# A change to a kernel

A Trainium2 kernel in Tile. Each change is traced through the code before it is run; then its result is given, and at the end why.

## The inputs

From the reference program:

~~~python
D_MODEL = 1024
BATCH = 1
SEQ = 2048
DEPTH = 1
DEC_BATCH = 1
DEC_SEQ = 32
PAST_LEN = 256
CHUNK = 64
Q_BLOCK = 128
MIX_WIDTH = D_MODEL
A_WIDTH = MIX_WIDTH // 2
B_WIDTH = MIX_WIDTH - A_WIDTH
A_HEADS = 4
A_DK = A_WIDTH // A_HEADS
A_DV = A_WIDTH // A_HEADS
B_HEADS = 8
B_DH = B_WIDTH // B_HEADS
D_FF = 4 * D_MODEL
EPS = 1e-6
SPLITS = [A_WIDTH, 2 * A_WIDTH, 3 * A_WIDTH, 4 * A_WIDTH,
          4 * A_WIDTH + B_WIDTH, 4 * A_WIDTH + 2 * B_WIDTH, 4 * A_WIDTH + 3 * B_WIDTH]
IN_COLS = 4 * A_WIDTH + 3 * B_WIDTH + B_HEADS
kernel_name = 'hymba_hgrn2_fox_streaming_step'
_drawn_inputs = setup_inputs
def setup_inputs(seed: int = 0) -> dict:
    key = jax.random.key(seed)
    ks = jax.random.split(key, 20)
    nrm = jax.random.normal
    f32 = jnp.float32
    return {
        'x_prompt': nrm(ks[0], (BATCH, SEQ, D_MODEL), f32),
        'x_sample': nrm(ks[1], (DEC_BATCH, DEC_SEQ, D_MODEL), f32),
        'cache_fox_k': nrm(ks[2], (DEPTH, DEC_BATCH, PAST_LEN, B_HEADS, B_DH), f32),
        'cache_fox_v': nrm(ks[3], (DEPTH, DEC_BATCH, PAST_LEN, B_HEADS, B_DH), f32),
        'cache_fox_logf': jax.nn.log_sigmoid(2.0 + nrm(ks[4], (DEPTH, DEC_BATCH, PAST_LEN, B_HEADS), f32)),
        'state_hgrn': 0.5 * nrm(ks[5], (DEPTH, DEC_BATCH, A_HEADS, A_DK, A_DV), f32),
        'norm1': 1.0 + 0.05 * nrm(ks[6], (DEPTH, D_MODEL), f32),
        'w_in': nrm(ks[7], (DEPTH, D_MODEL, IN_COLS), f32) * D_MODEL ** -0.5,
        'b_fox_f': 2.0 + 0.1 * nrm(ks[8], (DEPTH, B_HEADS), f32),
        'q_norm_gain': 1.0 + 0.05 * nrm(ks[9], (DEPTH, B_DH), f32),
        'k_norm_gain': 1.0 + 0.05 * nrm(ks[10], (DEPTH, B_DH), f32),
        'hgrn_lb_logits': 0.1 * nrm(ks[11], (DEPTH + 1, A_WIDTH), f32),
        'hgrn_out_norm': 1.0 + 0.05 * nrm(ks[12], (DEPTH, A_WIDTH), f32),
        'w_out': nrm(ks[13], (DEPTH, MIX_WIDTH, D_MODEL), f32) * MIX_WIDTH ** -0.5,
        'norm2': 1.0 + 0.05 * nrm(ks[14], (DEPTH, D_MODEL), f32),
        'w_up': nrm(ks[15], (DEPTH, D_MODEL, D_FF), f32) * D_MODEL ** -0.5,
        'w_down': nrm(ks[16], (DEPTH, D_FF, D_MODEL), f32) * D_FF ** -0.5,
    }
def setup_inputs(seed=0):
    import zlib
    import numpy as np
    out = dict(_drawn_inputs(seed))
    spreads = {}
    factors = {'cache_fox_logf': 2.709, 'q_norm_gain': 4.83, 'hgrn_out_norm': 2.832}
    for name, (base, spread) in spreads.items():
        noise = np.random.default_rng([zlib.crc32(name.encode()), seed]).standard_normal(out[name].shape)
        drawn = base * np.exp(spread * noise) if base else spread * noise
        out[name] = __import__('jax').numpy.asarray(drawn.astype(out[name].dtype))
    for name, factor in factors.items():
        out[name] = (out[name] * factor).astype(out[name].dtype)
    return out
~~~

## The kernel

This version passes the check below. Parts that the changes do not touch are left out, as marked.

~~~python
import heapq
from contextlib import ExitStack
import concourse.bass as bass
import concourse.tile as tile
from concourse import mybir
from concourse.masks import make_identity
from concourse._compat import with_exitstack
F32 = mybir.dt.float32
F32R = mybir.dt.float32r
BF16 = mybir.dt.bfloat16
U32 = mybir.dt.uint32
AF = mybir.ActivationFunctionType
ALU = mybir.AluOpType
AX = mybir.AxisListType
PSUM = bass.MemoryType.PSUM
DRAM = bass.MemoryType.DRAM
P = 128
D = 1024
KT = D // P
T = 2048
TS = 32
PAST = 256
NK = PAST + TS
HB = 8
DH = 64
HA = 4
CH = 64
FF = 4096
EPS = 1e-6
NEG = -1.0e30
SQ = 2
QN = [544 if q == SQ else 512 for q in range(4)]
QCH = [[(0, 272), (272, 272)] if q == SQ else [(0, 512)] for q in range(4)]
QT = [[(0, 128), (128, 128), (256, 128), (384, 128)] + ([(512, 32)] if q == SQ else []) for q in range(4)]
class Flow:
    def __init__(self):
        self.t = 0.0
        self.n = 0
        self.q = []
    def spawn(self, gen, lat=0.0):
        self.n += 1
        heapq.heappush(self.q, (self.t + lat, self.n, gen))
    def step(self):
        due, n, gen = heapq.heappop(self.q)
        self.t = max(self.t, due)
        lat = next(gen, None)
        if lat is not None:
            heapq.heappush(self.q, (self.t + lat, n, gen))
    def pump(self):
        while self.q and self.q[0][0] <= self.t:
            self.step()
    def until(self, cond):
        while not cond():
            self.step()
    def dense(self, *gens):
        for g in gens:
            for _ in g:
                self.pump()
# ... lines 59 to 66 left out
):
# ... lines 68 to 70 left out
    KLAT, QLAT, HLAT, SL = 9.0, 8.0, 7.0, 4.5
    BLAT, TLAT, MLAT = 7.5, 1.2, 4.0
    PACE = [2.0, 2.0, 2.6, 3.5]
    AT = 9
    def mm(out, lhsT, rhs, start, stop):
        n = rhs.free_size()
        if rhs.dtype == F32:
            flow.t += max(n, 32) * 4 * 0.00042
        else:
            flow.t += n * 0.00042 if n >= 256 else 0.213
        pe.matmul(out, lhsT, rhs, start=start, stop=stop)
    def tp(out, in_, idn):
        flow.t += 0.109
        pe.transpose(out, in_, idn)
# ... lines 85 to 93 left out
    dram = ctx.enter_context(tc.tile_pool(name="dram", bufs=1, space=DRAM))
    const = ctx.enter_context(tc.tile_pool(name="const", bufs=1))
    acts = ctx.enter_context(tc.tile_pool(name="acts", bufs=2))
    wpool = ctx.enter_context(tc.tile_pool(name="wpool", bufs=2))
    rows = ctx.enter_context(tc.tile_pool(name="rows", bufs=2))
    small = ctx.enter_context(tc.tile_pool(name="small", bufs=4))
    att = ctx.enter_context(tc.tile_pool(name="att", bufs=2))
    ps_x = ctx.enter_context(tc.tile_pool(name="ps_x", bufs=3, space=PSUM))
    ps_o = ctx.enter_context(tc.tile_pool(name="ps_o", bufs=1, space=PSUM))
    ps_stack = ExitStack()
    ps_mm = ps_stack.enter_context(tc.tile_pool(name="ps_mm", bufs=2, space=PSUM))
    ps_tr = ps_stack.enter_context(tc.tile_pool(name="ps_tr", bufs=2, space=PSUM))
    KS = dram.tile([HB, P, T], F32, name="KS")
    QS = dram.tile([HB, P, T], F32, name="QS")
    VS = dram.tile([T, HB, P], F32, name="VS")
    NC = dram.tile([HB, 2, T], F32, name="NC")
    MTH = dram.tile([D, T + TS], F32, name="MTH")
    MTL = dram.tile([D, T + TS], F32, name="MTL")
    X2 = dram.tile([544, D], F32, name="X2")
    KSS = dram.tile([TS, HB * DH], F32, name="KSS")
    QSS = dram.tile([HB * DH, TS], F32, name="QSS")
    VSS = dram.tile([TS, HB * DH], F32, name="VSS")
    NCS = dram.tile([HB, NK], F32, name="NCS")
    act.preload_act_table_set("natural_log_exp_and_others")
    identr = const.tile([P, P], F32R, name="identr")
    ident = identr.bitcast(F32)
    id0 = rows.tile([P, P], F32, tag="id0", name="id0", bufs=1)
    make_identity(nc, id0)
    dve.tensor_copy(identr, id0)
    phalf = const.tile([P, 8], F32, name="phalf")
    pool.memset(phalf, -0.5)
    def rstd(out, ss, n, cnt):
        pool.tensor_scalar(out, ss, 1.0 / cnt, EPS, op0=ALU.mult, op1=ALU.add)
        pool.tensor_tensor(out, out, phalf[0:out.shape[0], 0:n], op=ALU.pow)
    def load_w(src, kt, ncols, pfx):
        raw = wpool.tile([P, kt, ncols], F32, tag="wraw", name=f"wr{pfx}", bufs=2)
        sp.dma_start(raw, src.rearrange("(k p) c -> p k c", p=P))
        hi = wpool.tile([P, kt, ncols], F32R, tag="whi", name=f"wh{pfx}")
        act.copy(hi, raw)
        lo = wpool.tile([P, kt, ncols], F32R, tag="wlo", name=f"wl{pfx}")
        pool.tensor_tensor(lo, raw, hi.bitcast(F32), op=ALU.subtract)
        return hi, lo
    def mm3(out, wh, wl, ah, al, kts):
        n = len(kts)
        for i, (kw, ka) in enumerate(kts):
            if i:
                yield
            mm(out, wh(kw), ah(ka), start=(i == 0), stop=False)
            mm(out, wh(kw), al(ka), start=False, stop=False)
            mm(out, wl(kw), ah(ka), start=False, stop=(i == n - 1))
    uid = [0]
    def nid():
        uid[0] += 1
        return uid[0]
    def new_acts(q):
        n = QN[q]
        u = nid()
        hi = acts.tile([P, KT, n], F32R, tag="ahi", name=f"ahi{u}")
        lo = acts.tile([P, KT, n], F32R, tag="alo", name=f"alo{u}")
        return hi, lo
    def to_acts(row, w, hi, lo, t0):
        for g in range(row.shape[1] // 512):
            tr = ps_tr.tile([P, 4, P], F32, tag="tr", name=f"ta{nid()}")
            for j in range(4):
                kt = 4 * g + j
                tp(tr[:, j, 0:w], row[0:w, kt * P:(kt + 1) * P], ident[0:w, 0:w])
            act.copy(hi[:, 4 * g:4 * g + 4, t0:t0 + w], tr[:, :, 0:w])
            dve.tensor_tensor(lo[:, 4 * g:4 * g + 4, t0:t0 + w], tr[:, :, 0:w],
                              hi.bitcast(F32)[:, 4 * g:4 * g + 4, t0:t0 + w], op=ALU.subtract)
            yield TLAT
    def tok_rows(pr, sm, q, t0, w):
        if t0 < 512:
            return pr[q * 512 + t0:q * 512 + t0 + w, :]
        return sm[0:w, :]
    def load_gain(src):
        gb = const.tile([P, D], F32, tag="gbc", name=f"gbc{nid()}")
        sp.dma_start(gb, src.partition_broadcast(P))
        return gb
    row_use = []
    gains = []
    def build(q, done, gb, getrow, src=None, first=False):
# ... lines 175 to 178 left out
        if first:
            src = acts.tile([P, 4, D], F32, tag="ahi", name="stage")
# ... lines 181 to 185 left out
        def prep(t0, w):
            if src is not None and t0 < 512:
                x = src[:, t0 // P, :]
                row = x if first else rows.tile([P, D], F32, tag="row", name=f"row{nid()}")
            else:
                row = rows.tile([P, D], F32, tag="row", name=f"row{nid()}")
                x = row
                sp.dma_start(row[0:w, :], getrow(q, t0, w))
            ss = small.tile([P, 2], F32, tag="ss", name=f"ss{nid()}")
            for g in range(2):
                junk = rows.tile([P, 512], BF16, tag="junk", name=f"junk{nid()}", bufs=1)
                act.activation(junk[0:w, :], x[0:w, 512 * g:512 * g + 512], AF.Square,
                               accum_out=ss[0:w, g:g + 1])
            r = small.tile([P, 1], F32, tag="rs", name=f"rs{nid()}")
# ... lines 200 to 215 left out
    def load_mix(q, M):
        hi, lo = new_acts(q)
        for g in range(4):
            for dst, src in ((hi, MTH), (lo, MTL)):
                d = dst.bitcast(F32)[:, 2 * g:2 * g + 2, :]
                m = src[256 * g:256 * g + 256, :].rearrange("(k p) t -> p k t", p=P)
                sp.dma_start(d[:, :, 0:512], m[:, :, q * 512:(q + 1) * 512])
                if q == SQ:
                    sp.dma_start(d[:, :, 512:544], m[:, :, T:T + TS])
                yield MLAT
        M[q] = (hi, lo)
    def inv_norm(ss, cnt):
        t = tt([P, 544])[:, 0:ss.free_size()]
        act.activation(t, ss, AF.Ln, scale=1.0 / cnt, bias=epsc)
        act.activation(t, t, AF.Exp, scale=-0.5)
        return t
    def squares(x):
        n = x.free_size()
        sq = tt([P, 544])[:, 0:n]
        pool.tensor_tensor(sq, x, x, op=ALU.mult)
        sh = tt([P, 544], F32R)[:, 0:n]
        act.copy(sh, sq)
        sl = tt([P, 544], F32R)[:, 0:n]
        pool.tensor_tensor(sl, sq, sh.bitcast(F32), op=ALU.subtract)
        return sh, sl
    tmp_stack = ExitStack()
    tmp = tmp_stack.enter_context(tc.tile_pool(name="tmp", bufs=12))
    def tt(shape, dt=F32, tag="t", bufs=None):
        return tmp.tile(shape, dt, tag=tag, name=f"{tag}{nid()}", bufs=bufs)
    def strip(col, A, qs, evac):
        hi, lo = load_w(w_in[:, col:col + P], KT, P, nid())
        for q in qs:
            ah, al = A[q]
            for c0, n in QCH[q]:
                ps = ps_mm.tile([P, 512], F32, tag="mm", name=f"mm{nid()}")
# ... lines 251 to 259 left out
    def fox_gate(A, qs):
        wf = tmp.tile([P, KT, HB], F32, tag="wf", name=f"wf{nid()}", bufs=1)
        sp.dma_start(wf, w_in[:, 3584:3592].rearrange("(k p) c -> p k c", p=P))
        w2 = tmp.tile([P, KT, 40], F32R, tag="w2", name=f"w2{nid()}", bufs=1)
        dve.tensor_scalar(w2, ones[:, 0:40].unsqueeze(1).to_broadcast([P, KT, 40]), 0.0, None, op0=ALU.mult)
        dve.tensor_copy(w2[:, :, 0:8], wf)
        dve.tensor_tensor(w2[:, :, 32:40], wf, w2.bitcast(F32)[:, :, 0:8], op=ALU.subtract)
        for q in qs:
            ah, al = A[q]
            z = tt([HB, 544])
            for c0, n in QCH[q]:
                ps = ps_mm.tile([P, 512], F32, tag="mm", name=f"mm{nid()}")
# ... lines 272 to 278 left out
    def gate_tail(q, z):
            nt = len(QT[q])
            tr = ps_tr.tile([P, 8, HB], F32, tag="tr", name=f"tg{nid()}")
            for i, (t0, w) in enumerate(QT[q]):
                tp(tr[0:w, i, :], z[:, t0:t0 + w], ident[0:HB, 0:HB])
            X = small.tile([P, 5, HB], F32, tag="lx", name=f"lx{nid()}", bufs=1)
            Y = small.tile([P, 5, HB], F32, tag="ly", name=f"ly{nid()}", bufs=1)
            U = small.tile([P, 5, HB], F32, tag="lu", name=f"lu{nid()}", bufs=1)
            E = small.tile([P, 5, HB], F32, tag="le", name=f"le{nid()}", bufs=1)
            parts = [(P, 0, 4)] + ([(TS, 4, 1)] if nt == 5 else [])
            for w, a, m in parts:
# ... lines 290 to 297 left out
                ez = small.tile([P, 5, HB], F32, tag="lz", name=f"lz{nid()}", bufs=1)[s]
# ... lines 299 to 304 left out
                dve.tensor_scalar(x_, x_, 0.0, None, op0=ALU.min)
                dve.tensor_tensor(x_, x_, e_, op=ALU.subtract)
            sp.dma_start(nlp[q * 512:(q + 1) * 512, :].rearrange("(t p) h -> p t h", p=P), X[:, 0:4, :])
            yield 6.0
            lt = ps_tr.tile([HB, 512], F32, tag="tr", name=f"tl{nid()}")
# ... lines 310 to 317 left out
            cprev[0] = small.tile([HB, 1], F32, tag="cl", name=f"cl{nid()}", bufs=2)
# ... lines 319 to 322 left out
            dve.scalar_tensor_tensor(out=cl[:, 0:512], in0=c[:, 0:512], scalar=-1.0,
                                     in1=ch.bitcast(F32)[:, 0:512], op0=ALU.mult, op1=ALU.subtract)
            sp.dma_start(NC[:, 0, q * 512:(q + 1) * 512], ch.bitcast(F32)[:, 0:512])
            sp.dma_start(NC[:, 1, q * 512:(q + 1) * 512], cl.bitcast(F32)[:, 0:512])
            if nt == 5:
                sp.dma_start(nls, X[0:TS, 4, :])
                cg = small.tile([P, 2, HB], F32, tag="cg", name="cg", bufs=1)
                sp.dma_start(cg, cache_logf[0, 0].rearrange("(t p) h -> p t h", p=P))
                st = ps_tr.tile([HB, 512], F32, tag="tr", name=f"tl{nid()}")
# ... lines 332 to 343 left out
    def fox_k(A, qs, s):
        bufs = {}
        def evac(q, c0, n, ps):
            if c0 == 0:
                bufs[q] = tt([P, 544])
            act.copy(bufs[q][:, c0:c0 + n], ps[:, 0:n])
            if c0 + n == QN[q]:
                return finish(q, bufs[q])
        def norm(q, tr, w, m):
            g = 2 * m
            sq = tt([P, 544])[0:w, 0:m * P]
            act.activation(sq, tr, AF.Square)
            kn = tt([P, 544])[0:w, 0:m * P]
            act.copy(kn, tr)
            ss = small.tile([P, 8], F32, tag="kss", name=f"kss{nid()}")[0:w, 0:g]
            dve.tensor_reduce(out=ss, in_=sq.rearrange("p (g d) -> p g d", d=DH), axis=AX.X, op=ALU.add)
            r = small.tile([P, 8], F32, tag="krs", name=f"krs{nid()}")[0:w, 0:g]
# ... lines 361 to 365 left out
        def finish(q, z):
            tr = ps_tr.tile([P, 512], F32, tag="tr", name=f"tk{nid()}")
# ... lines 368 to 373 left out
            tb = ps_tr.tile([P, 512], F32, tag="tr", name=f"tk{nid()}")
# ... lines 375 to 378 left out
            lo = tt([P, 544], F32R)
            dve.tensor_tensor(lo[:, 0:512], tb, hi.bitcast(F32)[:, 0:512], op=ALU.subtract)
            store_pair(KS, q, s, lo, hi)
            fox_done[q] += 1
            if QN[q] > 512:
                yield 1.0
                tr = ps_tr.tile([P, 512], F32, tag="tr", name=f"tk{nid()}")
# ... lines 386 to 391 left out
    def store_pair(S, q, s, first, second):
        cols = slice(q * 512, (q + 1) * 512)
        for e in range(2):
            h = 2 * s + e
            sp.dma_start(S[h, 0:64, cols], first.bitcast(F32)[64 * e:64 * e + 64, 0:512])
            sp.dma_start(S[h, 64:128, cols], second.bitcast(F32)[64 * e:64 * e + 64, 0:512])
    def fox_q(A, qs, s):
        bufs = {}
        def evac(q, c0, n, ps):
            if c0 == 0:
                bufs[q] = tt([P, 544])
            act.copy(bufs[q][:, c0:c0 + n], ps[:, 0:n])
            if c0 + n == QN[q]:
                return finish(q, bufs[q])
        def norm(z, sh, sl):
            n = z.free_size()
            ss = ps_tr.tile([P, 512], F32, tag="tr", name=f"tq{nid()}")
            mm(ss[:, 0:n], two, sh, start=True, stop=False)
            mm(ss[:, 0:n], two, sl, start=False, stop=True)
            r = inv_norm(ss[:, 0:n], DH)
            dve.scalar_tensor_tensor(out=z, in0=z, scalar=qg, in1=r, op0=ALU.mult, op1=ALU.mult)
        def finish(q, z):
# ... lines 414 to 419 left out
            lo = tt([P, 544], F32R)
            dve.tensor_tensor(lo[:, 0:512], z[:, 0:512], hi.bitcast(F32)[:, 0:512], op=ALU.subtract)
            store_pair(QS, q, s, hi, lo)
            fox_done[q] += 1
# ... lines 424 to 428 left out
    def fox_v(A, qs, s):
        bufs = {}
        def evac(q, c0, n, ps):
            if c0 == 0:
                bufs[q] = tt([P, 544])
            act.copy(bufs[q][:, c0:c0 + n], ps[:, 0:n])
            if c0 + n == QN[q]:
                return finish(q, bufs[q])
        def finish(q, z):
            tr = ps_tr.tile([P, 512], F32, tag="tr", name=f"tv{nid()}")
# ... lines 439 to 445 left out
            for e in range(2):
                hl = tt([P, 544], F32R)
                o4 = hl[:, 0:512].rearrange("p (t x d) -> p t x d", x=2, d=DH)
                dve.tensor_copy(o4[:, :, 0, :], v4[:, :, e, :])
                dve.tensor_tensor(o4[:, :, 1, :], v4[:, :, e, :], o4.bitcast(F32)[:, :, 0, :], op=ALU.subtract)
                sp.dma_start(VS[q * 512:(q + 1) * 512, 2 * s + e, :].rearrange("(t p) c -> p t c", p=P),
                             hl.bitcast(F32)[:, 0:512].rearrange("p (t c) -> p t c", c=P))
            fox_done[q] += 1
            yield 0.5
            if QN[q] > 512:
                tr = ps_tr.tile([P, 512], F32, tag="tr", name=f"tv{nid()}")
# ... lines 457 to 463 left out
    FOX_N = [25 if q == SQ else 13 for q in range(4)]
    def fox(A, qs):
        yield from fox_gate(A, qs)
        for s in range(4):
            yield from fox_k(A, qs, s)
            yield from fox_v(A, qs, s)
            yield from fox_q(A, qs, s)
# ... lines 471 to 476 left out
    MIX_N = [HA + HB + 1 if q == SQ else HA + HB for q in range(4)]
    def c3(a):
        return a.rearrange("p (c s) -> p c s", s=CH)
    def hgrn(A, qs, h):
        st = {q: {} for q in qs}
        if S_cur[h] is None:
            S_cur[h] = tmp.tile([P, P], F32, tag=f"S{h}", name=f"S{h}i", bufs=2)
            dve.memset(S_cur[h], 0.0)
        def evac_f(q, c0, n, ps):
# ... lines 486 to 502 left out
            cols = small.tile([P, 3, 9], F32, tag="hc", name=f"hc{nid()}", bufs=4)
            b3 = c3(b[:, 0:512])
            dve.tensor_copy(cols[:, 0, 0:8], b3[:, :, 32])
            dve.tensor_tensor(cols[:, 1, 0:8], b3[:, :, 63], b3[:, :, 32], op=ALU.subtract)
            dve.tensor_copy(cols[:, 2, 0:8], b3[:, :, 63])
            if n > 512:
                dve.tensor_copy(cols[:, 0, 8:9], b[:, 528:529])
                dve.tensor_tensor(cols[:, 1, 8:9], b[:, 543:544], b[:, 528:529], op=ALU.subtract)
                dve.tensor_copy(cols[:, 2, 8:9], b[:, 543:544])
            nco = 9 if n > 512 else 8
            t = e
            dve.tensor_tensor(c3(t[:, 0:512]), b3, cols[:, 0, 0:8].unsqueeze(2).to_broadcast([P, 8, CH]),
                              op=ALU.subtract)
            if n > 512:
                dve.tensor_scalar(t[:, 512:n], b[:, 512:n], cols[:, 0, 8:9], None, op0=ALU.subtract)
            ec = small.tile([P, 3, 9], F32, tag="he", name=f"he{nid()}", bufs=4)
            act.activation(ec[:, :, 0:nco], cols[:, :, 0:nco], AF.Exp)
# ... lines 520 to 525 left out
        def evac_q(q, c0, n, ps):
# ... lines 527 to 534 left out
            EL = ec[:, 2, 0:8].rearrange("p (i two) -> p i two", two=2)
            cc = small.tile([P, 4, 8], F32, tag="hcc", name=f"hcc{nid()}", bufs=4)
# ... lines 537 to 546 left out
            QE = tt([P, 544])
            dve.tensor_tensor(c3(QE[:, 0:512]), c3(qr[:, 0:512]),
                              cc[:, 0, :].unsqueeze(2).to_broadcast([P, 8, CH]), op=ALU.mult)
            QX = tt([P, 4, CH], tag="qx", bufs=2)
# ... lines 551 to 556 left out
        def q_tail(q, d, qr, kr, QE, QX, K2, ec, dec):
# ... lines 558 to 562 left out
            ap = ps_x.tile([P, 4, P], F32, tag="x", name=f"xa{nid()}")
# ... lines 564 to 572 left out
            kp = ps_tr.tile([P, 4, P], F32, tag="tr", name=f"th{nid()}")
# ... lines 574 to 577 left out
            if n > 512:
                yield 0.5
                qt, ktl = qr[:, 512:544], kr[:, 512:544]
                ap = ps_x.tile([P, 512], F32, tag="x", name=f"xa{nid()}")
# ... lines 582 to 587 left out
                kp = ps_tr.tile([P, 512], F32, tag="tr", name=f"th{nid()}")
# ... lines 589 to 593 left out
        def evac_i(q, c0, n, ps):
            d = st[q]
            if c0 == 0:
                d["z"] = tt([P, 544])
            z = d["z"]
            act.copy(z[:, c0:c0 + n], ps[:, 0:n])
            if c0 + n < QN[q]:
                return None
            return i_tail(q, d, z)
        def i_tail(q, d, z):
            vp = ps_tr.tile([P, 4, P], F32, tag="tr", name=f"th{nid()}")
# ... lines 605 to 613 left out
            up = ps_x.tile([P, 4, P], F32, tag="x", name=f"xu{nid()}")
# ... lines 615 to 619 left out
            op = ps_x.tile([P, 4, P], F32, tag="x", name=f"xo{nid()}")
            QE, at, dec = d["QE"], d["at"], d["dec"]
            for i in range(4):
                mm(op[:, i, :], S_cur[h], QE[:, i * P:(i + 1) * P], start=True, stop=False)
                mm(op[:, i, :], v[:, i, :], at[:, i, :], start=False, stop=True)
                sn = tmp.tile([P, P], F32, tag=f"S{h}", name=f"S{h}_{nid()}", bufs=2)
# ... lines 626 to 635 left out
            if QN[q] > 512:
                yield 0.5
                ec = d["ec"]
                vp = ps_tr.tile([P, 512], F32, tag="tr", name=f"th{nid()}")
# ... lines 640 to 645 left out
                xp_ = ps_x.tile([P, 512], F32, tag="x", name=f"xu{nid()}")
# ... lines 647 to 658 left out
            for c0, w in ((0, 512), (512, TS))[0:1 + (n > 512)]:
                c = slice(c0, c0 + w)
                ss = ps_tr.tile([P, 512], F32, tag="tr", name=f"th{nid()}")
# ... lines 662 to 683 left out
        def g_tail(q, d, g):
# ... lines 685 to 692 left out
            ml = tt([P, 544], F32R)[:, 0:n]
            dve.tensor_tensor(ml, o, mh.bitcast(F32), op=ALU.subtract)
            for dst, src in ((MTH, mh), (MTL, ml)):
                sp.dma_start(dst[h * P:(h + 1) * P, q * 512:(q + 1) * 512], src.bitcast(F32)[:, 0:512])
# ... lines 697 to 700 left out
        def scan():
            yield from strip(512 + h * P, A, qs, evac_f)
            yield from strip(h * P, A, qs, evac_q)
            yield from strip(1024 + h * P, A, qs, evac_i)
        return scan(), strip(1536 + h * P, A, qs, evac_g)
    cnt = {"kb0": 0, "kb1": 0, "qc": 0}
    def att_load_q(h, qb):
        qA = att.tile([P, 512], F32R, tag="qA", name=f"qA{nid()}")
        sp.dma_start(qA.bitcast(F32), QS[h, :, qb * 512:(qb + 1) * 512])
        i = cnt["qc"] % 2
        cnt["qc"] += 1
        qC = qCs[i]
        sp.dma_start(qC.bitcast(F32)[0:64, :], QS[h, 0:64, qb * 512:(qb + 1) * 512])
        return qA, qC, mpads[i]
    def att_load_kb(h, kb, w):
        kB = kBs[2 * w + cnt[f"kb{w}"] % 2]
        cnt[f"kb{w}"] += 1
        sp.dma_start(kB.bitcast(F32)[0:64, :], KS[h, 64:128, kb * 512:(kb + 1) * 512])
        sp.dma_start(kB.bitcast(F32)[64:66, :], NC[h, :, kb * 512:(kb + 1) * 512])
        return kB
    def att_max(h, qb, qC, mpad):
        mc = small.tile([P, 4, 4], F32, tag="mc", name=f"mc{nid()}", bufs=2)
        for kb in range(qb + 1):
            kB = att_load_kb(h, kb, 0)
            for j in range(4):
                n = 512 if kb < qb else max(256, P * (j + 1))
                mx = ps_x.tile([P, 512], F32, tag="x", name=f"mx{nid()}")
                mm(mx[:, 0:n], qC[0:96, j * P:(j + 1) * P], kB[0:96, 0:n], start=True, stop=True)
                if kb == qb:
                    dve.tensor_tensor(mx[:, j * P:n], mx[:, j * P:n], wq[:, 0:n - j * P], op=ALU.add)
                dve.tensor_reduce(out=mc[:, j, kb:kb + 1], in_=mx[:, 0:n], axis=AX.X, op=ALU.max)
                yield
        nm = small.tile([P, 4], F32, tag="nm", name=f"nm{nid()}", bufs=2)
        dve.tensor_reduce(out=nm, in_=mc[:, :, 0:qb + 1], axis=AX.X, op=ALU.max, negate=True)
        dve.tensor_copy(mpad[:, :, 0], nm)
        dve.tensor_tensor(mpad[:, :, 1], nm, mpad.bitcast(F32)[:, :, 0], op=ALU.subtract)
        yield
        yield
        mt = ps_tr.tile([P, 4, P], F32R, tag="tr", name=f"mt{nid()}")
# ... lines 740 to 743 left out
    def att_main(h, qb, qA, qC):
        ot = ps_o.tile([P, 512], F32, tag="ot", name=f"ot{nid()}")
        acc = att.tile([P, 512], F32, tag="acc", name=f"acc{nid()}")
        last = 4 * qb + 3
        pvs = []
        for kb in range(qb + 1):
            kB = att_load_kb(h, kb, 1)
            kA = att.tile([P, 512], F32R, tag="kA", name=f"kA{nid()}")
            sp.dma_start(kA.bitcast(F32), KS[h, :, kb * 512:(kb + 1) * 512])
            V = att.tile([P, 4, P], F32R, tag="V", name=f"V{nid()}")
# ... lines 754 to 756 left out
            for i in range(4):
# ... lines 758 to 760 left out
                st = ps_x.tile([P, 512], F32, tag="x", name=f"st{nid()}")
# ... lines 762 to 769 left out
                ph = att.tile([P, 512], F32R, tag="ph", name=f"ph{nid()}", bufs=LAG + 1)
                act.copy(ph[:, off:], st[:, off:])
                pl = att.tile([P, 512], F32R, tag="pl", name=f"pl{nid()}", bufs=LAG + 1)
                dve.tensor_tensor(pl[:, off:], st[:, off:], ph.bitcast(F32)[:, off:], op=ALU.subtract)
                if kt == 0:
                    dve.tensor_copy(acc, st)
                else:
                    dve.tensor_tensor(acc[:, off:], acc[:, off:], st[:, off:], op=ALU.add)
                def pv(V=V, i=i, ph=ph, pl=pl, off=off, kt=kt):
                    mm(ot[:, off:], V[:, i, :], ph[:, off:], start=(kt == 0), stop=False)
                    mm(ot[:, off:], V[:, i, :], pl[:, off:], start=False, stop=(kt == last))
                pvs.append(pv)
                yield pace[0]
        for pv in pvs:
            pv()
            yield pace[0] / 2
        flow.spawn(att_end(h, qb, ot, acc), 0.0)
    def att_end(h, qb, ot, acc):
        r_ = slice(64 * (h % 2), 64 * (h % 2) + 64)
        ah = att.tile([P, 512], F32R, tag="ph", name=f"ach{nid()}", bufs=LAG + 1)
        act.copy(ah, acc)
        al = att.tile([P, 512], F32R, tag="pl", name=f"acl{nid()}", bufs=LAG + 1)
        dve.tensor_tensor(al, acc, ah.bitcast(F32), op=ALU.subtract)
        os = att.tile([P, 512], F32, tag="os", name=f"os{nid()}", bufs=1)
        act.copy(os[r_, :], ot[0:64, :])
        dve.tensor_tensor(os[r_, :], os[r_, :], ot[64:128, :], op=ALU.add)
        yield 2.0
        rs = ps_x.tile([P, 512], F32, tag="x", name=f"rs{nid()}")
        mm(rs, sel[:, h % 2, :], ah, start=True, stop=False)
        mm(rs, sel[:, h % 2, :], al, start=False, stop=True)
        act.activation(acc[r_, :], rs[r_, :], AF.Ln)
        act.activation(acc[r_, :], acc[r_, :], AF.Exp, scale=-1.0)
        dve.tensor_tensor(os[r_, :], os[r_, :], acc[r_, :], op=ALU.mult)
        mh = att.tile([P, 512], F32R, tag="ph", name=f"mh{nid()}", bufs=LAG + 1)
        act.copy(mh[r_, :], os[r_, :])
        ml = att.tile([P, 512], F32R, tag="pl", name=f"ml{nid()}", bufs=LAG + 1)
        dve.tensor_tensor(ml[r_, :], os[r_, :], mh.bitcast(F32)[r_, :], op=ALU.subtract)
        cols = slice(qb * 512, (qb + 1) * 512)
        f = slice(512 + h * DH, 512 + (h + 1) * DH)
        sp.dma_start(MTH[f, cols], mh.bitcast(F32)[r_, :])
        sp.dma_start(MTL[f, cols], ml.bitcast(F32)[r_, :])
        mix_done[qb] += 1
        att_done[qb] += 1
    LAG = 2
    pace = [0.0]
    def attention(units, each):
        h, qb = units[0]
        qA, qC, mpad = att_load_q(h, qb)
        yield 3.0
        for _ in att_max(h, qb, qC, mpad):
            yield 0.6
        for i, (h, qb) in enumerate(units):
            pace[0] = each[qb]
            nx = None
            if i + 1 < len(units):
                h1, qb1 = units[i + 1]
                n = att_load_q(h1, qb1)
                nx = att_max(h1, qb1, n[1], n[2])
                steps, have = 4 * (qb1 + 1) + 4, 0
            m, tot = 0, 4 * (qb + 1)
            for lat in att_main(h, qb, qA, qC):
                m += 1
                yield lat / 2
                while nx is not None and have < steps * m // (tot + 1):
                    have += 1
                    if next(nx, -1) is None:
                        yield 0.3
                yield lat / 2
            if nx is not None:
                for _ in nx:
                    yield 0.6
                qA, qC, mpad = n
    sample_done = []
    def sample_attention():
        ck = cache_k[0, 0].rearrange("(t p) h d -> p t (h d)", p=P)
        cv = cache_v[0, 0].rearrange("(t p) h d -> p t (h d)", p=P)
        for hp in range(4):
            c = slice(hp * P, (hp + 1) * P)
            kc = tt([P, 2, P], tag="kc", bufs=1)
            sp.dma_start(kc, ck[:, :, c])
            vc = tt([P, 2, P], tag="vc", bufs=1)
            sp.dma_start(vc, cv[:, :, c])
            kv = tt([TS, 2, P], tag="kv", bufs=1)
            for i, src in enumerate((KSS, VSS)):
                sp.dma_start(kv[:, i, :], src[:, c])
            om = tt([TS, P], tag="om", bufs=1)
            for e in range(2):
                h = 2 * hp + e
                hc = slice(e * DH, (e + 1) * DH)
                kT = tt([65, 320], tag="kT", bufs=1)
                sp.dma_start(kT[64:65, 0:NK], NCS[h:h + 1, :])
                dve.memset(kT[64:65, NK:320], 1.0)
                sp.dma_start(kT[0:DH, NK:320], QSS[h * DH:(h + 1) * DH, :])
                yield 3.0
                tr = ps_tr.tile([P, 512], F32, tag="tr", name=f"ts{nid()}")
                for t in range(2):
                    tp(tr[0:DH, t * P:(t + 1) * P], kc[:, t, hc], ident)
                tp(tr[0:DH, 256:288], kv[:, 0, hc], ident[0:TS, 0:TS])
                act.copy(kT[0:DH, 0:NK], tr[0:DH, 0:NK])
                yield 1.0
                sps = ps_x.tile([P, 512], F32, tag="x", name=f"sx{nid()}")
                mm(sps[0:TS, 0:NK], kT[:, NK:320], kT[:, 0:NK], start=True, stop=True)
                dve.tensor_tensor(sps[0:TS, PAST:NK], sps[0:TS, PAST:NK], wq[0:TS, 0:TS], op=ALU.add)
                nm = small.tile([P, 1], F32, tag="snm", name=f"snm{nid()}")
                dve.tensor_reduce(out=nm[0:TS], in_=sps[0:TS, 0:NK], axis=AX.X, op=ALU.max, negate=True)
                p = tt([TS, NK], tag="sp", bufs=1)
                l = small.tile([P, 1], F32, tag="sl", name=f"sl{nid()}")
                act.activation(p, sps[0:TS, 0:NK], AF.Exp, bias=nm[0:TS], accum_out=l[0:TS])
                dve.reciprocal(l[0:TS], l[0:TS])
                yield 3.0
                pt = ps_tr.tile([P, 512], F32, tag="tr", name=f"ts{nid()}")
                for t in range(2):
                    tp(pt[:, t * TS:(t + 1) * TS], p[:, t * P:(t + 1) * P], ident[0:TS, 0:TS])
                tp(pt[0:TS, 64:96], p[:, PAST:NK], ident[0:TS, 0:TS])
                pT = tt([P, 96], tag="pT", bufs=1)
                act.copy(pT[:, 0:64], pt[:, 0:64])
                act.copy(pT[0:TS, 64:96], pt[0:TS, 64:96])
                yield 1.2
                ov = ps_x.tile([P, 512], F32, tag="x", name=f"so{nid()}")
                mm(ov[0:TS, 0:DH], pT[:, 0:TS], vc[:, 0, hc], start=True, stop=False)
                mm(ov[0:TS, 0:DH], pT[:, TS:2 * TS], vc[:, 1, hc], start=False, stop=False)
                mm(ov[0:TS, 0:DH], pT[0:TS, 64:96], kv[:, 1, hc], start=False, stop=True)
                dve.tensor_scalar(om[:, hc], ov[0:TS, 0:DH], l[0:TS], None, op0=ALU.mult)
            yield 0.5
            tr = ps_tr.tile([P, 512], F32, tag="tr", name=f"ts{nid()}")
            tp(tr[:, 0:TS], om, ident[0:TS, 0:TS])
            mh = tt([P, TS], F32R, tag="smh", bufs=1)
            act.copy(mh, tr[:, 0:TS])
            ml = tt([P, TS], F32R, tag="sml", bufs=1)
            dve.tensor_tensor(ml, tr[:, 0:TS], mh.bitcast(F32), op=ALU.subtract)
            f = slice(512 + hp * P, 512 + (hp + 1) * P)
            sp.dma_start(MTH[f, T:T + TS], mh.bitcast(F32))
            sp.dma_start(MTL[f, T:T + TS], ml.bitcast(F32))
        mix_done[SQ] += 1
        sample_done.append(1)
    out_done = [0] * 4
    y_done = [0] * 4
    def acc_tile(ffp):
        return ffp.tile([P, 4352], F32, tag="acc", name=f"acc{nid()}")
    def by_tokens(a):
        return a[:, 0:4 * D].rearrange("p (t c) -> p t c", c=D)
    def load_x(q, X, ffp):
        X[q] = by_tokens(acc_tile(ffp))
        for hf in range(2):
            for t in range(4):
                c = slice(512 * hf, 512 * hf + 512)
                sp.dma_start(X[q][:, t, c], xp[q * 512 + t * P:q * 512 + (t + 1) * P, c])
                yield MLAT
    def add_tokens(acc, ah, al, w, evac=None):
        for hf in range(2):
            c = slice(512 * hf, 512 * hf + 512)
            hi, lo = load_w(w[:, c], 2, 512, nid())
            for t in range(4):
                ts = slice(t * P, (t + 1) * P)
                ps = ps_mm.tile([P, 512], F32, tag="mm", name=f"mm{nid()}")
                yield from mm3(ps, lambda k: ah(k)[:, ts], lambda k: al(k)[:, ts],
                               lambda k: hi[:, k, :], lambda k: lo[:, k, :], [(0, 0), (1, 1)])
                dve.tensor_tensor(acc[:, t, c], acc[:, t, c], ps, op=ALU.add)
                if evac is not None:
                    flow.spawn(evac(t, c), 1.5)
                yield
    def out_proj(q, M, X, ffp):
        mh, ml = M[q]
        if q != SQ:
            for g in range(KT // 2):
                yield from add_tokens(X[q], lambda k: mh[:, 2 * g + k, :], lambda k: ml[:, 2 * g + k, :],
                                      w_out[256 * g:256 * g + 256, :])
            out_done[q] = KT
            return
        for s in range(KT):
            cs = slice(s * P, (s + 1) * P)
            hi, lo = load_w(w_out[:, cs], KT, P, nid())
            ob = ffp.tile([P, 544], F32, tag="r", name=f"ob{nid()}", bufs=1)
            xt = ffp.tile([TS, P], F32, tag="xs", name=f"xs{nid()}", bufs=2)
            sp.dma_start(xt, xs[:, cs])
            for c0, n in QCH[q]:
                ps = ps_mm.tile([P, 512], F32, tag="mm", name=f"mm{nid()}")
                yield from mm3(ps[:, 0:n], lambda k: hi[:, k, :], lambda k: lo[:, k, :],
                               lambda k: mh[:, k, c0:c0 + n], lambda k: ml[:, k, c0:c0 + n],
                               [(k, k) for k in range(KT)])
                act.copy(ob[:, c0:c0 + n], ps[:, 0:n])
                yield
            flow.spawn(out_tail(q, cs, X[q], xt, ob), 0.8)
    def out_tail(q, cs, x2, xt, ob):
        tr = ps_tr.tile([P, 4, P], F32, tag="tr", name=f"tx{nid()}")
        for i in range(4):
            tp(tr[:, i, :], ob[:, i * P:(i + 1) * P], ident)
        dve.tensor_tensor(x2[:, :, cs], x2[:, :, cs], tr, op=ALU.add)
        sp.dma_start(X2[0:512, cs].rearrange("(t p) c -> p t c", p=P), x2[:, :, cs])
        tr = ps_tr.tile([P, 4, P], F32, tag="tr", name=f"tx{nid()}")
        tp(tr[0:TS, 0, :], ob[:, 512:544], ident)
        dve.tensor_tensor(xt, xt, tr[0:TS, 0, :], op=ALU.add)
        sp.dma_start(X2[512:544, cs], xt)
        out_done[q] += 1
        yield 0.1
    GS = 2
    NG = FF // (GS * P)
    def ffn(q, H, X, ffp, inner=None, at=None):
        hh, hl = H[q]
        yac = []
        def up(f, us):
            hi, lo = load_w(w_up[:, f * P:(f + 1) * P], KT, P, nid())
            uh = ffp.tile([P, 544], F32R, tag="uh", name=f"uh{nid()}", bufs=GS + 1)
            ul = ffp.tile([P, 544], F32R, tag="ul", name=f"ul{nid()}", bufs=GS + 1)
            for c0, n in QCH[q]:
                ps = ps_mm.tile([P, 512], F32, tag="mm", name=f"mm{nid()}")
                yield from mm3(ps[:, 0:n], lambda k: hi[:, k, :], lambda k: lo[:, k, :],
                               lambda k: hh[:, k, c0:c0 + n], lambda k: hl[:, k, c0:c0 + n],
                               [(k, k) for k in range(KT)])
                r = ffp.tile([P, 544], F32, tag="r", name=f"r{nid()}", bufs=1)
                act.activation(r[:, 0:n], ps[:, 0:n], AF.Relu)
                dve.tensor_tensor(r[:, 0:n], r[:, 0:n], r[:, 0:n], op=ALU.mult)
                act.copy(uh[:, c0:c0 + n], r[:, 0:n])
                dve.tensor_tensor(ul[:, c0:c0 + n], r[:, 0:n], uh.bitcast(F32)[:, c0:c0 + n], op=ALU.subtract)
                yield
            us.append((uh, ul))
        def store(t, c):
            r0 = q * 512 + t * P
            sp.dma_start(yp[r0:r0 + P, c], X[q][:, t, c])
            y_done[q] += 1
            yield 0.1
        def down(g, us):
            w = w_down[g * GS * P:(g + 1) * GS * P, :]
            if q != SQ:
                yield from add_tokens(X[q], lambda k: us[k][0], lambda k: us[k][1], w,
                                      store if g == NG - 1 else None)
                return
            if g == 0:
                yac.append(acc_tile(ffp).rearrange("p (d n) -> p d n", n=544))
            for hf in range(2):
                hi, lo = load_w(w[:, 512 * hf:512 * hf + 512], GS, 512, nid())
                for e in range(4):
                    ws = slice(e * P, (e + 1) * P)
                    for c0, n in QCH[q]:
                        ps = ps_mm.tile([P, 512], F32, tag="mm", name=f"mm{nid()}")
                        yield from mm3(ps[:, 0:n], lambda k: hi[:, k, ws], lambda k: lo[:, k, ws],
                                       lambda k: us[k][0][:, c0:c0 + n], lambda k: us[k][1][:, c0:c0 + n],
                                       [(k, k) for k in range(GS)])
                        ya = yac[0][:, 4 * hf + e, c0:c0 + n]
                        if g == 0:
                            dve.tensor_copy(ya, ps[:, 0:n])
                        else:
                            dve.tensor_tensor(ya, ya, ps[:, 0:n], op=ALU.add)
                        yield
        prev = None
        for g in range(NG):
            us = []
            for f in range(GS):
                yield from up(g * GS + f, us)
                if f == 0 and prev is not None:
                    yield from down(g - 1, prev)
            prev = us
            if g == at:
                yield from inner()
        yield from down(NG - 1, prev)
        if q == SQ:
            flow.spawn(y_tail(q, yac[0], ffp), 2.0)
    def y_tail(q, yac, ffp):
        for dt in range(KT):
            cs = slice(dt * P, (dt + 1) * P)
            xt = rows.tile([P, D], F32, tag="row", name=f"xy{nid()}")[:, 0:640].rearrange("p (t c) -> p t c", c=P)
            sp.dma_start(xt[:, 0:4, :], X2[0:512, cs].rearrange("(t p) c -> p t c", p=P))
            sp.dma_start(xt[0:TS, 4, :], X2[512:544, cs])
            yield 5.0
            tr = ps_tr.tile([P, 4, P], F32, tag="tr", name=f"ty{nid()}")
            for j in range(4):
                tp(tr[:, j, :], yac[:, dt, j * P:(j + 1) * P], ident)
            dve.tensor_tensor(xt[:, 0:4, :], xt[:, 0:4, :], tr, op=ALU.add)
            sp.dma_start(yp[q * 512:(q + 1) * 512, cs].rearrange("(t p) c -> p t c", p=P), xt[:, 0:4, :])
            tr = ps_tr.tile([P, 4, P], F32, tag="tr", name=f"ty{nid()}")
            tp(tr[0:TS, 0, :], yac[:, dt, 512:544], ident)
            dve.tensor_tensor(xt[0:TS, 4, :], xt[0:TS, 4, :], tr[0:TS, 0, :], op=ALU.add)
            sp.dma_start(ys[:, cs], xt[0:TS, 4, :])
            yield 5.0
    A, M, H = {}, {}, {}
    def xrow(q, t0, w):
        return tok_rows(xp, xs, q, t0, w)
    def x2row(q, t0, w):
        return X2[t0:t0 + w, :]
    def after(cond, make):
        while not cond():
            yield 0.5
        yield from make()
    def start(cond, make):
        flow.spawn(after(cond, make))
    def heads(qs, hs, late=False):
        gates = []
        for h in hs:
            scan, g = hgrn(A, qs, h)
            yield from scan
            if not late:
                yield from g
            else:
                gates.append(g)
        for g in gates:
            yield from g
    flow.spawn(build(0, A, None, xrow, None, True))
    flow.until(lambda: 0 in A)
    zero = tt([P, 544])[:, 0:512]
    dve.memset(zero, 0.0)
    wq = const.tile([P, 256], F32, name="wq")
    pool.affine_select(out=wq, in_=zero[:, 0:256], compare_op=ALU.is_ge, fill=NEG, base=0,
                       pattern=[[-1, 256]], channel_multiplier=1)
    wk = const.tile([P, 256], F32, name="wk")
    pool.affine_select(out=wk, in_=zero[:, 0:256], compare_op=ALU.is_ge, fill=NEG, base=-128,
                       pattern=[[1, 256]], channel_multiplier=-1)
    ones = tmp.tile([P, P], F32, name="ones", tag="ones", bufs=1)
    dve.memset(ones, 1.0)
    tri = tmp.tile([P, P], F32, name="tri", tag="tri", bufs=1)
    pool.affine_select(out=tri, in_=ones, compare_op=ALU.is_ge, fill=0.0, base=0,
                       pattern=[[1, P]], channel_multiplier=-1)
    sel = const.tile([P, 2, P], F32R, name="sel")
    dve.tensor_copy(sel, zero[:, 0:256].rearrange("p (e m) -> p e m", e=2))
    for e in range(2):
        dve.tensor_copy(sel[:, e, 64 * e:64 * e + 64], ones[:, 0:64])
    kg = tmp.tile([P, DH], F32, name="kg", tag="kg", bufs=1)
    sp.dma_start(kg, k_gain[0].partition_broadcast(P))
    qg = const.tile([P, 1], F32, name="qg")
    for e in range(2):
        sp.dma_start(qg[64 * e:64 * e + 64, :], q_gain[0].rearrange("(p o) -> p o", o=1))
    dve.tensor_scalar(qg, qg, float(DH) ** -0.5, None, op0=ALU.mult)
    epsc = const.tile([P, 1], F32, name="epsc")
    dve.memset(epsc, EPS)
    oner = tmp.tile([P, P], F32R, name="oner", tag="oner", bufs=1)
    dve.tensor_copy(oner, ones)
    two = tmp.tile([P, P], F32R, name="two", tag="two", bufs=1)
    for e in range(2):
        dve.tensor_copy(two[64 * e:64 * e + 64, :], sel.bitcast(F32)[64 * e:64 * e + 64, e, :])
    bfox = const.tile([P, HB], F32, name="bfox")
    sp.dma_start(bfox, b_fox_f[0].partition_broadcast(P))
    og = const.tile([P, HA], F32, name="og")
    sp.dma_start(og, out_norm[0].rearrange("(h p) -> p h", p=P))
    lbl = const.tile([P, 2, HA], F32, name="lbl")
    sp.dma_start(lbl, lb_logits.rearrange("r (h p) -> p r h", p=P))
    lmx = const.tile([P, HA], F32, name="lmx")
    dve.tensor_tensor(lmx, lbl[:, 0, :], lbl[:, 1, :], op=ALU.max)
    lex = const.tile([P, 2, HA], F32, name="lex")
    for r in range(2):
        dve.tensor_tensor(lex[:, r, :], lbl[:, r, :], lmx, op=ALU.subtract)
    act.activation(lex, lex, AF.Exp)
    dve.tensor_tensor(lmx, lex[:, 0, :], lex[:, 1, :], op=ALU.add)
    dve.reciprocal(lmx, lmx)
    lb = const.tile([P, HA], F32, name="lb")
    dve.tensor_tensor(lb, lex[:, 0, :], lmx, op=ALU.mult)
    oml = const.tile([P, HA], F32, name="oml")
    dve.tensor_scalar(oml, lb, -1.0, 1.0, op0=ALU.mult, op1=ALU.add)
    kBs = []
    for i in range(4):
        t = const.tile([98, 512], F32R, name=f"kB{i}")
        dve.tensor_copy(t[64:98, :], zero[64:98, :])
        dve.tensor_copy(t[96:98, :].rearrange("p (a b) -> p a b", b=P),
                        ones[96:98, :].unsqueeze(1).to_broadcast([2, 4, P]))
        kBs.append(t)
    qCs = []
    for i in range(2):
        t = const.tile([98, 512], F32R, name=f"qC{i}")
        dve.tensor_copy(t[64:98, :], zero[64:98, :])
        dve.tensor_copy(t[64:66, :].rearrange("p (a b) -> p a b", b=P),
                        ones[64:66, :].unsqueeze(1).to_broadcast([2, 4, P]))
        qCs.append(t)
    mpads = []
    for i in range(2):
        mpads.append(const.tile([P, 4, 2], F32R, name=f"mpad{i}"))
    smask = tmp.tile([P, 544], F32, tag="smask", name="smask", bufs=1)
    dve.memset(smask, 1.0)
    dve.memset(smask[:, 0:512].rearrange("p (c s) -> p c s", s=CH)[:, :, 0], 0.0)
    dve.memset(smask[:, 512:513], 0.0)
    ATs = []
    for i in range(2):
        t = tmp.tile([P, 4, P], F32, tag=f"AT{i}", name=f"AT{i}", bufs=1)
        dve.memset(t, 0.0)
        ATs.append(t)
    gb1 = gains[0]
    flow.spawn(build(1, A, gb1, xrow))
    flow.dense(fox(A, (0,)))
    flow.until(lambda: 1 in A)
    flow.dense(fox(A, (1,)))
    start(lambda: fox_done[0] == FOX_N[0] and fox_done[1] == FOX_N[1],
          lambda: attention([(h, qb) for qb in (0, 1) for h in range(HB)], PACE))
    flow.dense(heads((0, 1), (0, 1)), heads((0,), (2, 3)))
    flow.spawn(build(2, A, gb1, xrow))
    flow.dense(heads((1,), (2, 3)))
    flow.until(lambda: 2 in A)
    flow.spawn(build(3, A, gb1, xrow))
    flow.dense(fox(A, (2,)))
    flow.until(lambda: 3 in A)
    flow.dense(fox(A, (3,)))
    start(lambda: fox_done[2] == FOX_N[2] and fox_done[3] == FOX_N[3] and att_done[1] == HB,
          lambda: attention([(h, qb) for qb in (2, 3) for h in range(HB)], PACE))
    start(lambda: fox_done[SQ] == FOX_N[SQ], sample_attention)
    flow.dense(heads((2, 3), (0, 1)), heads((2,), (2, 3)))
    start(lambda: mix_done[0] == MIX_N[0], lambda: load_mix(0, M))
    flow.dense(heads((3,), (2, 3), True))
    flow.until(lambda: all(g == HA for g in hg_done) and sample_done)
    tmp_stack.close()
    ps_stack.close()
    ps_mm = ctx.enter_context(tc.tile_pool(name="ps_mm2", bufs=3, space=PSUM))
    ps_tr = ctx.enter_context(tc.tile_pool(name="ps_tr2", bufs=1, space=PSUM))
    ffp = ctx.enter_context(tc.tile_pool(name="ffp", bufs=2))
    gb2 = load_gain(norm2[0])
    X = {}
    def mix(q):
        start(lambda: mix_done[q] == MIX_N[q], lambda: load_mix(q, M))
    def out_then_norm(q):
        flow.until(lambda: q in M)
        yield from out_proj(q, M, X, ffp)
        start(lambda: out_done[q] == KT, lambda: build(q, H, gb2, x2row, X[q]))
    for _ in load_x(0, X, ffp):
        pass
    flow.spawn(load_x(1, X, ffp))
    mix(1)
    flow.dense(out_then_norm(0))
    flow.dense(out_then_norm(1))
    flow.until(lambda: 0 in H)
    flow.dense(ffn(0, H, X, ffp))
    flow.until(lambda: 1 in H and y_done[0] == 8)
    mix(2)
    flow.spawn(load_x(2, X, ffp), 20.0)
    flow.dense(ffn(1, H, X, ffp, lambda: out_then_norm(2), AT))
    flow.until(lambda: 2 in H and y_done[1] == 8)
    mix(3)
    flow.spawn(load_x(3, X, ffp), 20.0)
    flow.dense(ffn(2, H, X, ffp, lambda: out_then_norm(3), AT))
    flow.until(lambda: 3 in H)
    flow.dense(ffn(3, H, X, ffp))
    flow.until(lambda: not flow.q)
_INS = ['x_prompt', 'x_sample', 'cache_fox_k', 'cache_fox_v', 'cache_fox_logf', 'state_hgrn',
        'norm1', 'w_in', 'b_fox_f', 'q_norm_gain', 'k_norm_gain', 'hgrn_lb_logits', 'hgrn_out_norm',
        'w_out', 'norm2', 'w_up', 'w_down']
_OUTS = [((1, 2048, 1024), 'float32'), ((1, 32, 1024), 'float32'),
# ... lines 1200 to 1203 left out
def kernel(**inputs):
# ... lines 1205 to 1211 left out
    for name in _INS:
        a = _np.ascontiguousarray(inputs[name])
        arrays[f"in_{name}_dram"] = a
        args.append(nc.dram_tensor(f"in_{name}_dram", a.shape, _mybir.dt.from_np(a.dtype), kind="ExternalInput").ap())
    for i, (shape, dtype) in enumerate(_OUTS):
        dt = _mybir.dt.from_np(_np.dtype(dtype))
        args.append(nc.dram_tensor(f"out_{i}_dram", shape, dt, kind="ExternalOutput").ap())
# ... lines 1219 to 1223 left out
~~~

## The check

Each version is built for the chip and then run in the instruction-level simulator with its race detector on. The run must end, and the outputs must be finite and agree with the reference within bounds. A version can fail by a data race, a semaphore race, a deadlock, NaN or inf, wrong values, a read of memory that it has not written, or a refusal by the build. The simulator fills memory that was never written with NaN and refuses most reads of bytes that still belong to an earlier tile. Tile gives a tile its slot at its first write; tiles of one tag take their slots in the order in which the code first writes them, while other ready work may be reordered; a deadlock over slots is found when the kernel is built.

## Change 1, to the kernel above

~~~diff
--- before.py
+++ after.py
@@ -976,11 +976,10 @@
                 yield from mm3(ps[:, 0:n], lambda k: hi[:, k, :], lambda k: lo[:, k, :],
                                lambda k: hh[:, k, c0:c0 + n], lambda k: hl[:, k, c0:c0 + n],
                                [(k, k) for k in range(KT)])
-                r = ffp.tile([P, 544], F32, tag="r", name=f"r{nid()}", bufs=1)
-                act.activation(r[:, 0:n], ps[:, 0:n], AF.Relu)
-                dve.tensor_tensor(r[:, 0:n], r[:, 0:n], r[:, 0:n], op=ALU.mult)
-                act.copy(uh[:, c0:c0 + n], r[:, 0:n])
-                dve.tensor_tensor(ul[:, c0:c0 + n], r[:, 0:n], uh.bitcast(F32)[:, c0:c0 + n], op=ALU.subtract)
+                z = ps[:, 0:n]
+                dve.scalar_tensor_tensor(out=z, in0=z, scalar=0.0, in1=z, op0=ALU.max, op1=ALU.mult)
+                act.copy(uh[:, c0:c0 + n], z)
+                dve.tensor_tensor(ul[:, c0:c0 + n], z, uh.bitcast(F32)[:, c0:c0 + n], op=ALU.subtract)
                 yield
             us.append((uh, ul))
         def store(t, c):
~~~

### Trace

1. The diff has one hunk, in `up` inside `ffn`. It removes the SBUF tile `r` (pool `ffp`, tag "r", bufs=1, [P,544] F32), the ScalarE Relu from PSUM into it, and the VectorE square. It adds `z = ps[:, 0:n]` and one VectorE `scalar_tensor_tensor` with in0, in1 and out all on the PSUM tile `ps` (pool `ps_mm2`, tag "mm", bufs=3). The `act.copy` to `uh` and the VectorE subtract to `ul` now read PSUM.

2. Arithmetic. The old value is relu(x) times relu(x). The new one is (in0 op0 scalar) op1 in1 = max(x, 0) * x. For x = 3: 3*3 = 9, old 9. For x = -2: 0 * -2 = -0.0, old 0. Downstream, -0.0 copies to `uh` as a zero and `ul` becomes -0.0 - (-0.0) = 0. The values agree. x is finite, so no 0*inf arises.

3. Operand legality of the added instruction. `out=z, in0=z, in1=z`, all three in PSUM. Is a VectorE instruction with two PSUM tensor inputs allowed? The Trainium skill's page "PSUM — Partial Sum Buffer" states that a VectorE instruction may take at most one tensor input from PSUM; given two, trn2 reads the second as zeros and reports no error. The scalar here is the immediate 0.0, so both in0 and in1 count as tensor inputs. The listed exceptions are pointer scalars and the inputs of the MATCH_VALUE_LOAD pairs, and in0 and in1 are neither.

4. Does the passing code contain such a pair? In `att_max`, `dve.tensor_tensor(mx[:, j * P:n], mx[:, j * P:n], wq[...])` has one PSUM input and one from SBUF `const`. `add_tokens` uses `acc` (SBUF) and `ps`. `att_end` has `os` (SBUF) and `ot` (PSUM). `i_tail` and `q_tail` are partly left out. In `ffn` the old square took `r` twice, from SBUF. `finish` in `fox_k` subtracts `tb` (PSUM) and `hi` (SBUF). In `inv_norm`, ScalarE reads one PSUM input. Every printed VectorE instruction has at most one PSUM tensor input, so the new form has no printed precedent.

5. What follows on the chip rule: with in1 read as zeros, z = max(x,0)*0 = 0 for every element, `uh` = 0, `ul` = 0, and `down` adds nothing. Y would then be only the residual, a finite wrong value. If instead the builder checks the operand rule, the kernel is refused before any run. The page says hardware reports no error; it does not say what a builder check does. Which of the two comes first is open, though an operand restriction is the kind of rule a build can see statically from the memory spaces.

6. Lifetime of `ps`. First trip, q = 0: QCH is [(0,512)], n = 512, one 2 KiB bank. mm3 issues 24 matmuls (8 k times 3), the last with stop=True. The new VectorE write comes after them by tile dependencies; `act.copy` reads after that write; the subtract reads `z` and `uh` after the copy. Tile orders same-bank accesses of two engines, so ScalarE and VectorE do not meet in the bank. Middle trip, q = 2: n = 272 twice, columns 0..271 of separate `ps` tiles, matching `c0 = 0` and `c0 = 272` in `uh`. Last, q = 3: as q = 0. `ps` frees after the subtract, and a following `mm` tile may wait on that, with no cycle: the subtract needs only `ps` and `uh`.

7. In-place output. Each element reads its own address and writes the same address in F32, 4-byte aligned; `act.copy` reads F32 and writes F32R in SBUF. The PSUM write does not touch has_written bits; the next group starts with start=True. Nothing fails here.

8. Tag "r". `out_proj` still allocates `ob` with tag "r", [P,544], bufs=1, so the pool keeps the slot for q = 2; its size is unchanged. With `up` no longer using it, only `ob` tiles rotate, each released after `out_tail`. No space growth and no new wait cycle. No semaphore is written by hand.

9. Weighing. The arithmetic, order, slots and spaces hold. The single fault is the pair in0 and in1, both in PSUM, certain on the first `up` of `ffn(0, ...)`. Its form is either a refusal by the build or finite wrong outputs. An operand that the hardware rules do not permit is seen from memory spaces alone, ahead of any simulated value; the refusal ranks first, wrong values second, and a pass remains possible if nothing models the rule.

Verdict before the run: the build refuses it (chance of passing: 14 in 100).

### Result

The version was refused by the build.

~~~text
AssertionError: scalar_tensor_tensor: in0 and in1 cannot both be in PSUM; an instruction reads at most one non-scalar input from PSUM (copy one to SBUF first)
  line 1183, in hymba_step: flow.dense(ffn(0, H, X, ffp))
  line 57, in dense: for _ in g:
  line 1017, in ffn: yield from up(g * GS + f, us)
  line 980, in up: dve.scalar_tensor_tensor(out=z, in0=z, scalar=0.0, in1=z, op0=ALU.max, op1=ALU.mult)
~~~

## Trying a fix

Step 3 found it: the message's `in0` and `in1` are both `z`, a view of `ps` in PSUM, at line 980 in `up`. A repair needs a square with one PSUM tensor input, still without tile `r`; no other printed VectorE instruction repeats the slip.

~~~diff
--- before.py
+++ after.py
@@ -978,5 +978,6 @@
                                [(k, k) for k in range(KT)])
                 z = ps[:, 0:n]
-                dve.scalar_tensor_tensor(out=z, in0=z, scalar=0.0, in1=z, op0=ALU.max, op1=ALU.mult)
+                dve.tensor_scalar(z, z, 0.0, None, op0=ALU.max)
+                act.activation(z, z, AF.Square)
                 act.copy(uh[:, c0:c0 + n], z)
                 dve.tensor_tensor(ul[:, c0:c0 + n], z, uh.bitcast(F32)[:, c0:c0 + n], op=ALU.subtract)
~~~

The VectorE maximum and the ScalarE `AF.Square` each read one PSUM tensor and write F32 back in place, so the refused pair is gone and `r` stays out of `up`. For x = 3 the result is 9, for x = -2 it is 0. Tile orders the two engines on `ps`, and no slot is added. The remaining risk is the rounding of `AF.Square`, already used in `prep` and `fox_k`, or a fault that the refusal hid. Chance of passing: 92 in 100.

The patched version passed the check.

The run confirms that the maximum and the square, each with one PSUM tensor input, pass the check; the patched version was not run on a chip. The patch cures the fault and keeps the aim of the change: `r` stays out of `up`, and `uh` and `ul` still come from `z` in PSUM. It gives up the single fused VectorE instruction, with the square now on ScalarE. No printed place needs the same mending.

## Why change 1 failed

The Trainium skill's page "PSUM — Partial Sum Buffer" has the deciding rule: a VectorE instruction takes at most one tensor input from PSUM, and a pointer scalar does not count, nor do the inputs of the MATCH_VALUE_LOAD pairs. The scalar here is the immediate 0.0, which is no tensor input, so `in0` and `in1` make two. Before the change the square was safe because ScalarE had first moved the Relu into an SBUF tile, so VectorE read both of its inputs from SBUF.

On a chip. The build refuses this version, so no program exists and nothing reaches a chip.

The trace in hindsight. The forecast was right, and step 3 decided it. One reason is too narrow: step 6 says that the subtract needs only `ps` and `uh`, but at `c0 = 0` it is also the first write of `ul`, so it needs a free "ul" slot of GS + 1 = 3. The code writes the `down` that frees that slot before the `up` that needs it, so the finding of no cycle stands.

Step 5 left open whether the build or the values would show the fault first; the result settles that the build does. Step 9's ranking of refusal first was a guess about an unseen builder check. Step 4 noted that `i_tail` and `q_tail` are partly left out, but the verdict does not rest on them.

To carry over. When a change makes a VectorE instruction read PSUM, count the instruction's non-scalar inputs that lie there, counting the same tile twice if it is both `in0` and `in1`. Outside the MATCH_VALUE_LOAD pairs, more than one breaks the rule, and for `scalar_tensor_tensor` the build refuses it.
